# A change to a kernel

A Trainium2 kernel in Tile for eight cores. Each change is traced through the code before it is run; then its result is given, and at the end why.

## The inputs

From the reference program:

~~~python
D_MODEL = 1024
BATCH = 1
SEQ = 1024
DEPTH = 1
DEC_BATCH = 1
DEC_SEQ = 256
PAST_LEN = 128
N_META = 16
ATTN_WIDTH = 512
HYENA_WIDTH = D_MODEL - ATTN_WIDTH
N_HEADS = 4
QK_NOPE = 128
QK_ROPE = 64
V_HEAD = ATTN_WIDTH // N_HEADS
Q_LORA = 256
KV_LORA = 128
ROPE_BASE = 10000.0
Q_BLOCK = 128
HYENA_ORDER = 2
SHORT_CONV = 3
FILTER_EMB = 33
FILTER_BANDS = (FILTER_EMB - 1) // 2
FILTER_HIDDEN = 64
N_FILTERS = HYENA_ORDER * 2 * HYENA_WIDTH
DECAY_TARGET = 1e-2
FAST_DECAY_PCT = 0.3
SLOW_DECAY_PCT = 1.5
D_FF = 4 * D_MODEL
NORM_EPS = 1e-6
IN_COLS = Q_LORA + KV_LORA + QK_ROPE + (HYENA_ORDER + 1) * HYENA_WIDTH
kernel_name = "hymba_mla_hyena_encoder"
~~~

The reference program's inputs, by name, type and shape, before any split over the cores:

~~~text
x_prompt: bfloat16 [1, 1024, 1024]
x_sample: bfloat16 [1, 256, 1024]
meta_tokens: bfloat16 [16, 1024]
pre_mix_g: bfloat16 [1, 1024]
w_in: bfloat16 [1, 1024, 1984]
q_norm_g: bfloat16 [1, 256]
w_uq: bfloat16 [1, 256, 768]
kv_norm_g: bfloat16 [1, 128]
w_ukv: bfloat16 [1, 128, 1024]
conv_w: bfloat16 [1, 3, 1536]
f_w1: bfloat16 [1, 33, 64]
f_b1: bfloat16 [1, 64]
f_freq: bfloat16 [1, 64]
f_w2: bfloat16 [1, 64, 64]
f_b2: bfloat16 [1, 64]
f_w3: bfloat16 [1, 64, 2048]
f_decay: bfloat16 [1, 2048]
hy_bias: bfloat16 [1, 2, 512]
attn_out_g: bfloat16 [1, 512]
hy_out_g: bfloat16 [1, 512]
w_o: bfloat16 [1, 1024, 1024]
post_mix_g: bfloat16 [1, 1024]
pre_mlp_g: bfloat16 [1, 1024]
w_ff1: bfloat16 [1, 1024, 4096]
w_ff2: bfloat16 [1, 4096, 1024]
post_mlp_g: bfloat16 [1, 1024]
~~~

## The kernel

This version passes the check below. Parts that the changes do not touch are left out, as marked.

~~~python
import numpy as np
from concourse import mybir
import concourse.bass as bass
from concourse.replica_groups import get_cc_xor_peer_info
F32, BF, F16 = mybir.dt.float32, mybir.dt.bfloat16, mybir.dt.float16
ACT = mybir.ActivationFunctionType
OP = mybir.AluOpType
AX = mybir.AxisListType
GROUP = [list(range(8))]
EPS = 1e-6
LP, LS = 1040, 272
TP, NTP, TS, NTS = 106, 5, 72, 2
WP, WS = TP * NTP, TS * NTS
# ... lines 14 to 158 left out
    for nm, (n, a, b) in sorted(SIZES.items(), key=lambda kv: (-(kv[1][2] - kv[1][1] >= 6), -kv[1][0])):
        if nm in INSIDE:
# ... lines 161 to 168 left out
    for nm, (host, o) in INSIDE.items():
# ... lines 170 to 174 left out
def _dft(L, T, nt, rows):
    W, H = T * nt, L // 2
# ... lines 177 to 199 left out
def _tables():
# ... lines 201 to 204 left out
    tv = np.zeros((128, 21), np.float32)
    for L, T, nt, o in ((LP, TP, NTP, 0), (LS, TS, NTS, 5)):
# ... lines 207 to 215 left out
    mats = np.concatenate([eye, -eye, fold, dup], 1).astype(np.float16)
    inv = 1.0 / (10000.0 ** (np.arange(0, 64, 2) / 64.0))
    rope = np.zeros((8, 128, 176), np.float32)
    for r in range(8):
        pos = np.concatenate([16 + 128 * r + np.arange(128), 16 + 32 * r + np.arange(32), np.arange(16)])
        ang = pos[None, :] * inv[:, None]
        c, s = np.cos(ang), np.sin(ang)
        rope[r] = np.concatenate([c, c, -s, s], 0)
# ... lines 224 to 229 stand in the diff
    d_dp = nc.inline_tensor(_dft(LP, TP, NTP, 112), name="dft_p")
    d_ds = nc.inline_tensor(np.ascontiguousarray(_dft(LS, TS, NTS, 80).transpose(1, 0, 2, 3)), name="dft_s")
    d_feats = nc.inline_tensor(feats_np, name="feats_c")
    d_tv = nc.inline_tensor(tv_np, name="tv_c")
# ... lines 234 to 240 stand in the diff
    es = ExitStack()
    with es:
        es.enter_context(nc.allow_non_contiguous_dma(reason="strips"))
        es.enter_context(nc.allow_low_precision(reason="16-bit operands"))
        es.enter_context(tc.manual_schedule(engines={mybir.EngineType.PE, mybir.EngineType.Activation, mybir.EngineType.DVE, mybir.EngineType.Pool, mybir.EngineType.SP}))
        cst = es.enter_context(tc.sbuf_pool(name="cst", bufs=1))
        rot = es.enter_context(tc.sbuf_pool(name="rot", bufs=2))
        rot_ln = es.enter_context(tc.sbuf_pool(name="rotln", bufs=2))
        rl = es.enter_context(tc.sbuf_pool(name="rl", bufs=3))
        ps1 = es.enter_context(tc.psum_pool(name="ps1", bufs=4))
        ps2 = es.enter_context(tc.psum_pool(name="ps2", bufs=2))
# ... lines 252 to 254 left out
        def TL(shape, dt, name, first=True):
            if name in made:
                return made[name]
            n = (2 if dt != F32 else 4) * int(np.prod(shape[1:]))
            assert n <= SIZES[name][0], (name, n)
# ... lines 260 to 268 stand in the diff
            tc.add_manual_dep(inst.ins, other.ins.name, SYNC_DEP, reason="load order")
        def bulk(out, in_, gate=None):
            i_ = sync.dma_start(out=out, in_=in_)
            if len(chain) >= 3:
                after(i_, chain[-3])
            if gate is not None:
                after(i_, gate)
            chain.append(i_)
            return i_
        mats = cst.tile([128, 512], F16, name="mats")
        I16, NI16, FM, DUP = (mats[:, 128 * i:128 * (i + 1)] for i in range(4))
        ones = cst.tile([128, 512], BF, name="ones")
# ... lines 281 to 283 left out
        xo1 = TL([128, 1024], BF, name="xo1")
        xo2 = TL([48, 1024], BF, name="xo2")
        vecF = TL([3, 128], BF, name="vecF")
        vecA = TL([8, 128], BF, name="vecA")
        vecK = TL([3, 128], BF, name="vecK")
        vecB = TL([11, 128], BF, name="vecB")
        vecC = TL([32, 128], BF, name="vecC")
        tv = TL([128, 21], F32, name="tv")
        ft = TL([33, 2, WP + WS], F16, name="ft")
        fw1 = TL([33, 64], BF, name="fw1")
        fw2 = TL([128, 128], BF, name="fw2")
        fw3 = TL([128, 4, 64], BF, name="fw3")
        dcr = TL([1, 4, 64], BF, name="dcr")
        wc = TL([128, 8, 512], BF, name="wc")
        rope = TL([128, 176], F32, name="rope")
        wu = TL([128, 8, 3, 64], BF, name="wu")
        vrow = {}
        def rows(q, tile_, base, lst):
            rowi = 0
            for nm, n in lst:
                q.dma_start(out=tile_[rowi:rowi + n, :], in_=ins[nm][0].rearrange("(k p) -> k p", p=128))
                vrow[nm] = base + rowi
                rowi += n
        sync.dma_start(out=xo1[:], in_=ins["x_prompt"][0, :, :])
        act.dma_start(out=mats[:], in_=d_mats[:, :])
        rows(act, vecA, 0, (("pre_mix_g", 8),))
# ... lines 310 to 347 stand in the diff
            b_ = bank()
            mm(b_[:, 0:n], src[:, :], I16[0:n, 0:n])
            dve.tensor_copy(dst, b_[:, 0:n])
        def V(nm, i=0, n=1):
            return vt[:, vrow[nm] + i:vrow[nm] + i + n]
        def warm(n):
            b_ = bank()
            for _ in range(n):
                mm(b_[:, :], ones[:, 0:128], ones[:, :])
        def colnorm(dst, sq_parts, n, dim):
            b_ = bank()
            for i, sp in enumerate(sq_parts):
                mm(b_[:, 0:n], ones[:, 0:128], sp, start=i == 0, stop=i == len(sq_parts) - 1)
            ms = rot_ln.tile([128, 176], F32, name="lg")
            act.activation(ms[:, 0:n], b_[:, 0:n], ACT.Ln, scale=1.0 / dim, bias=epsT[:, 0:1])
            act.activation(dst, ms[:, 0:n], ACT.Exp, scale=-0.5)
        def rstd(dst, src, P, dim):
            ms = rot.tile([128, 1], F32, name="ms")
            act.activation(ms[0:P, :], src, ACT.Ln, scale=1.0 / dim, bias=epsT[0:P, 0:1])
            act.activation(dst, ms[0:P, :], ACT.Exp, scale=-0.5)
        def adv(gen, n=1):
            for _ in range(n):
                if next(gen, gen) is gen:
# ... lines 371 to 383 stand in the diff
                    nd = need.get(id(g_))
# ... lines 385 to 402 stand in the diff
                    continue
                if out[0] == "need":
                    need[id(g_)] = out[1]
                    continue
# ... lines 407 to 427 stand in the diff
        kva = TL([128, 8, 2, 160], F16, name="kva")
        for lo, hi in ((0, 2), (1042, 1046), (1318, 1320)):
            dve.memset(aT[:, :, lo:hi], 0.0)
        CF = WP + WS
        MAGIC = 12582912.0
# ... lines 433 to 441 stand in the diff
            act.activation(junk[0:P, :], xt[0:P, :], ACT.Square, accum_out=ss[0:P, :])
            rs = rot.tile([128, 1], F32, name="rs")
            rstd(rs[0:P, :], ss[0:P, :], P, 1024)
            return rs
        def xscale(xt, P, c0, rs):
            dg = rot.tile([128, 128], F16, name="dg")
            dve.tensor_scalar(dg[0:P, 0:P], I16[0:P, 0:P], rs[0:P, :], None, OP.mult)
            for kk in range(2):
# ... lines 450 to 497 stand in the diff
                mm(ck[:, m * 176:(m + 1) * 176], wc[:, k, 256 + m * 128:384 + m * 128], aown[:, k, :], start=k == 0, stop=k == 7)
        pieces = []
        for lo in (0, 337):
            b = bank()
            mm(b[:, 0:337], fw2[:, :], hid1[:, lo:lo + 337])
# ... lines 503 to 558 stand in the diff
            for hf in (0, 4):
                bulk(w1[k][:, hf:hf + 4, :], ins["w_ff1"][0, hf * 128:(hf + 4) * 128, 512 * k:512 * (k + 1)].rearrange("(k p) c -> p k c", p=128), gate=gate)
        xA, xB = TL([128, 512], BF, name="xA"), TL([128, 512], BF, name="xB")
        xS = TL([128, 256], BF, name="xS")
        gmP, glP = TL([128, 512], BF, name="gmP"), TL([128, 512], BF, name="glP")
        gmS, glS = TL([128, 256], BF, name="gmS"), TL([128, 256], BF, name="glS")
        def late_rows():
# ... lines 566 to 570 left out
            for j in range(4):
                for tl, nm in ((gmS, "post_mix_g"), (glS, "post_mlp_g")):
                    sync.dma_start(out=tl[32 * j:32 * (j + 1), :], in_=ins[nm][:, 256 * j:256 * (j + 1)].to_broadcast([32, 256]))
                sync.dma_start(out=xS[32 * j:32 * (j + 1), :], in_=ins["x_sample"][0, :, 256 * j:256 * (j + 1)])
        KP = TL([128, 2, 2, WP], F32, name="KP")
        KS = TL([128, 2, 2, WS], F32, name="KS")
        cbs = {}
# ... lines 578 to 590 stand in the diff
                eng.memset(tq[0:1, 0, 0, o_, 1, :], 0.0)
            sd = TL([T, 2, 2, nt, 2, 64], F16, name="sd%d" % L)
            cb = TL([T, 4, nt, 2, 64], F16, name="cb%d" % L)
            for ab in range(2):
                f_, g_ = tq[:, ab, :, :, 0, :], tq[:, ab, :, :, 1, :]
                eng.tensor_tensor(sd[:, 0, ab], f_, g_, OP.add)
                eng.tensor_tensor(sd[:, 1, ab], f_, g_, OP.subtract)
            fl = lambda a: a.rearrange("p i o c -> p (i o c)")
            for ty in range(2):
                eng.tensor_tensor(fl(cb[:, 2 * ty]), fl(sd[:, ty, 0]), fl(sd[:, ty, 1]), OP.add if ty == 0 else OP.subtract)
                eng.tensor_tensor(fl(cb[:, 2 * ty + 1]), fl(sd[:, ty, 0]), fl(sd[:, ty, 1]), OP.subtract if ty == 0 else OP.add)
            cbs[L] = cb
            yield 0.0, (("dve", 3.0),) if nt > 2 else (("pool", 4.0),), key
        def get(nch):
            return dbl()[:] if nch == 2 else bank()[:].unsqueeze(1)
        def spectra(o_, T, nt, W, D, K, L):
            yield "need", "cb%d" % L
            cb = cbs[L]
            nch = 2 if W > 512 else 1
            cw_ = W // nch
            for ri in range(2):
                t = get(nch)
                for c in range(nch):
                    for i in range(nt):
                        mm(t[0:64, c, 0:cw_], cb[:, 2 * ri, i, o_, :], D[0:T, ri, i, c * cw_:(c + 1) * cw_], start=i == 0, stop=i == nt - 1)
                        mm(t[64:128, c, 0:cw_], cb[:, 2 * ri + 1, i, o_, :], D[0:T, 2 + ri, i, c * cw_:(c + 1) * cw_], start=i == 0, stop=i == nt - 1)
                act.mul(K[:, o_, ri, :].rearrange("p (c w) -> p c w", c=nch), t[:, 0:nch, 0:cw_], 1.0 / L)
                pool.tensor_scalar(K[0:64, o_, ri, 0:1], K[0:64, o_, ri, 0:1], 0.5, None, OP.mult)
                busy("act", 0.65 if nch == 2 else 0.35)
                yield 0.27 * nt if nch == 2 else 0.15, (), ("K%s%d" % ("p" if nch == 2 else "s", o_) if ri else None)
        qa = TL([128, 4, 160], F16, name="qa")
        qr = TL([128, 4, 160], F16, name="qr")
        def queries():
# ... lines 624 to 662 left out
        Z = TL([128, 3, CU], F16, name="Z")
        pool.memset(Z[:, :, 0:1], 0.0)
        pool.memset(Z[:, :, CU - 1:CU], 0.0)
        def uproj(g):
            t = dbl()
            for c in range(2):
                w_ = 266
                for k in range(8):
                    a0 = 1 + c * w_
                    mm(t[0:64, c, 0:w_], wu[:, k, g, :], aT[:, k, a0:a0 + w_], start=k == 0, stop=k == 7)
                    b0 = 1043 - c * w_
                    mm(t[64:128, c, 0:w_], wu[:, k, g, :], aT[:, k, b0:b0 - w_:-1], start=k == 0, stop=k == 7)
            act.copy(U[:, g, 0:532].rearrange("p (c w) -> p c w", c=2), t[:, :, 0:266])
            yield 2.2, (("act", 0.7),)
            b = bank()
            for k in range(8):
                mm(b[0:64, 0:146], wu[:, k, g, :], aT[:, k, SB_:SB_ + 146], start=k == 0, stop=k == 7)
                b0 = SB_ + 274
# ... lines 681 to 686 stand in the diff
                    mm(t[:, c, 0:265], dgc[:, 3 * j + g, :], U[:, g, 265 * c + j:265 * c + j + 265], start=j == 0, stop=j == 2)
            dve.tensor_copy(Z[:, g, 1:1 + WP].rearrange("p (c w) -> p c w", c=2), t[:, :, 0:265])
            pool.memset(Z[64:128, g, 1:2], 0.0)
            yield 0.85, (("dve", 0.7),), "zp%d" % g
            b = bank()
            for j in range(3):
                mm(b[:, 0:WS], dgc[:, 3 * j + g, :], U[:, g, SOFF + j:SOFF + j + WS], start=j == 0, stop=j == 2)
            dve.tensor_copy(Z[:, g, SOFF + 1:SOFF + 1 + WS], b[:, 0:WS])
            pool.memset(Z[64:128, g, SOFF + 1:SOFF + 2], 0.0)
            yield 0.25, (("dve", 0.3),), "zs%d" % g
        def hyena(T, nt, W, D, K, base, sfx):
# ... lines 698 to 702 left out
            for o_ in range(2):
                gate = Z[:, o_, base:base + W]
# ... lines 705 to 740 left out
                for c in range(nch):
                    sl = slice(c * cw_, (c + 1) * cw_)
                    for i in range(nt):
                        st, sp = i == 0, i == nt - 1
                        mm(t[0:64, c, 0:cw_], YT[:, 0, i, 0:64], D[0:T, 0, i, sl], start=st, stop=False)
                        mm(t[64:128, c, 0:cw_], YT[:, 0, i, 64:128], D[0:T, 4, i, sl], start=st, stop=False)
                    for i in range(nt):
                        st, sp = i == 0, i == nt - 1
# ... lines 749 to 767 left out
            P, L = (128, LP) if nch == 2 else (32, LS)
            hsd = hsds[sfx]
            b = bank()
            for S in range(8):
                t0 = 16 + P * S
                c0 = t0 if S < 4 else W - 1 - L + t0
# ... lines 774 to 781 left out
        def attention():
# ... lines 783 to 791 left out
            sm = TL([128, 5, 8], F32, name="sm")
# ... lines 793 to 798 left out
            def keys(j0):
                b = bank()
                for j in range(j0, min(10, j0 + 4)):
                    src = kva[:, j, 0, 0:128] if j < 8 else kss[:, (j - 8) * 128:(j - 7) * 128]
                    mm(b[:, (j - j0) * 128:(j - j0 + 1) * 128], src, I16)
                n = min(10, j0 + 4) - j0
                (act.copy if j0 != 4 else dve.tensor_copy)(kvK[:, j0:j0 + n, :].rearrange("p j c -> p (j c)"), b[:, 0:n * 128])
# ... lines 806 to 812 stand in the diff
                    b = bank()
                    mm(b[:], qa[:, h, 0:128], kva[:, 4 * c:4 * c + 4, 0, 0:128], start=True, stop=False)
                    mm(b[:], qr[:, h, 0:128], kva[:, 4 * c:4 * c + 4, 1, 0:128], start=False, stop=True)
                    dve.tensor_reduce(sm[:, h, c:c + 1], b[:], AX.X, OP.max)
                    sc_[h].append(b)
                dve.tensor_scalar(sm[:, h, 0:1], sm[:, h, 0:1], sm[:, h, 1:2], mxm[:, h:h + 1], OP.max, OP.max)
                dve.tensor_scalar(sm[:, h, 1:2], sm[:, h, 0:1], -SCL, None, OP.mult)
                Pt = TL([128, 1040], F16, name="Pt%d" % (h % 2))
                for c in range(2):
# ... lines 822 to 833 stand in the diff
                        mm(b[:, j * 128:(j + 1) * 128], Pt[:, (4 * c + j) * 128:(4 * c + j + 1) * 128], dg[:])
                    (act.copy if c else dve.tensor_copy)(PT[:, 4 * c:4 * c + 4, h, :], b[:].rearrange("p (j q) -> p j q", j=4))
                b = bank()
                mm(b[0:16, 0:128], Pt[:, 1024:1040], dg[:])
                dve.tensor_copy(PTm[:, h, :], b[0:16, 0:128])
            def head(h):
                yield "need", ("att" if h < 2 else "tr%d" % (h - 2))
# ... lines 841 to 851 stand in the diff
            keys(4)
            yield 0.25, (("dve", 0.6),)
            keys(8)
            yield 0.25, (("act", 0.7),)
# ... lines 856 to 877 left out
            dg = rot.tile([128, 128], F16, name="dga")
# ... lines 879 to 909 left out
                dve.scalar_tensor_tensor(mx[:, h, :], oS[:, h, :], V("attn_out_g", h), ro[:], OP.mult, OP.mult)
            yield 0.4, (("act", 0.6), ("dve", 1.2)), "mx"
        def mixhalf():
            yield "need", "mx"
            for nm, P, c0, n in GR:
                mixb[nm] = bank()
                for k in range(4):
                    for j in range(128 // P):
                        mm(mixb[nm][P * j:P * (j + 1), 0:n], mx[:, k, c0:c0 + P], wo[:, k, j * n:(j + 1) * n], start=k == 0, stop=False)
                yield 1.0, ()
        GR = (("A", 64, 0, 512), ("B", 64, 64, 512), ("S", 32, 128, 256))
# ... lines 921 to 929 stand in the diff
                yield "need", key
            load_w1(0)
            load_w1(1)
            late_rows()
            for k in (2, 3, 4):
                load_w1(k)
            yield 0.0, ()
# ... lines 937 to 945 stand in the diff
        def hys():
            yield from hyena(TS, NTS, WS, dsm, KS, SOFF + 1, "s")
            yield "need", "hsdp"
            send("s")
            yield 0.0, ()
        def then(*gens):
            for g_ in gens:
                yield from g_
        def guarded(key, gen):
            yield "need", key
            yield from gen
        def at(t, gen):
            yield "at", t
# ... lines 959 to 981 stand in the diff
            st = rot.tile([128, 2], F32, name="hst")
            hq = act.activation(junk[0:P], hrcs[sfx][:], ACT.Square, accum_out=st[0:P, 0:1])
            hst.append(st)
        for k in (5, 6, 7):
# ... lines 986 to 990 left out
        for (P, c0, hrc), st in zip(((128, 0, hrcs["p"]), (32, 128, hrcs["s"])), hst):
            rstd(st[0:P, 1:2], st[0:P, 0:1], P, 512)
            dg = rot.tile([128, 128], F16, name="hdg")
# ... lines 994 to 1017 left out
        for nm, P, c0, n in GR:
            proj(lambda k: wo[:, k, :], mx, range(4, 8), P, c0, n, mixb[nm], 0, 7)
        for nm, P, c0, n in GR:
            ssq[nm] = square(mixb[nm][:, 0:n], n)
            yg[nm] = TL([128, n], F32, name="yg" + nm)
            dve.tensor_tensor(yg[nm][:], mixb[nm][:, 0:n], (gmS if nm == "S" else gmP)[:], OP.mult)
        for nm, P, c0, n in GR:
# ... lines 1025 to 1028 left out
        for nm, P, c0, n in GR:
            hbf[nm] = TL([128, n], BF, name="hb" + nm)
            dve.scalar_tensor_tensor(hbf[nm][:], yg[nm][:], rs_[nm][:, 0:1], xg[nm][:], OP.mult, OP.add)
        for nm, P, c0, n in GR:
            nt = n // 128
# ... lines 1034 to 1061 left out
        for step, lo in enumerate(range(0, 32, 3)):
# ... lines 1063 to 1084 left out
            dve.scalar_tensor_tensor(zgs[nm][:], ys[nm][:, 0:n], qv[nm], (glS if nm == "S" else glP)[:], OP.mult, OP.mult)
            yield
        def emit(cc, gi, nm, P, c0, n):
# ... lines 1088 to 1092 left out
            o_ = TL([128, n], BF, name="oSm" if nm == "S" else "o" + nm)
            dve.scalar_tensor_tensor(o_[:], zgs[nm][:], rs[:, 0:1], hres[nm][:], OP.mult, OP.add)
            for arm in tc.SwitchCoreId([mybir.EngineType.Pool], n=128):
                r = arm.logical % 8
                to = get_cc_xor_peer_info(arm.logical, r, node_id_4=arm.node_id_4)
                cc.remote_dma(gat[nm][:, r, :], o_[:], remote_sem=cc.sems[gi], pid=to.peer_pid,
                              routing_id=to.peer_routing_id, dma_engine_mask=to.peer_dma_mask)
                if r == 0:
                    tot = sum(bin(get_cc_xor_peer_info(arm.logical ^ q, q, node_id_4=arm.node_id_4).peer_dma_mask).count("1") for q in range(8))
                    cc.wait_inc(cc.sems[gi], tot, acquire=[gat[nm][:]])
        def store(nm, P, c0, n):
            for j in range(128 // P):
                if nm == "S":
                    dst = outs[1][0].rearrange("(r t) (j c) -> j t r c", r=8, j=4)[j]
                else:
                    dst = outs[0][0].rearrange("(r ab t) (j c) -> ab j t r c", r=8, ab=2, j=2)[0 if nm == "A" else 1, j]
                (act if j % 2 and nm == "S" else sync).dma_start(out=dst, in_=gat[nm][P * j:P * (j + 1), :, :])
        with tc.collective(replica_groups=GROUP, shared_outs=[gat[nm][:] for nm in ("A", "B", "S")], sems=3) as cc:
# ... lines 1111 to 1119 left out
        for g_ in GR:
            store(*g_)
~~~

## The check

Each version is built for the chip and then run in the instruction-level simulator with its race detector on. The run must end, and the outputs must be finite and agree with the reference within bounds. A version can fail by a data race, a semaphore race, a deadlock, NaN or inf, wrong values, a read of memory that it has not written, or a refusal by the build. The simulator fills memory that was never written with NaN and refuses most reads of bytes that still belong to an earlier tile. Tile gives a tile its slot at its first write; tiles of one tag take their slots in the order in which the code first writes them, while other ready work may be reordered; a deadlock over slots is found when the kernel is built.

## Change 1, to the kernel above

~~~diff
--- before.py
+++ after.py
@@ -224,6 +224,84 @@
     q = np.arange(128)
     pats = np.concatenate([(q[:, None] % m == q[None, :] % m) for m in (64, 32)], 1).astype(np.float32)
     return feats, tv, mats, rope, pats
+def _span(a):
+    (ps, pn), rest = a.ap[0], a.ap[1:]
+    p0, f0 = divmod(a.offset, ps) if ps else (0, a.offset)
+    lo = f0 + sum(min(0, st * (n - 1)) for st, n in rest)
+    hi = f0 + sum(max(0, st * (n - 1)) for st, n in rest) + 1
+    return p0, p0 + pn, lo, hi
+class _Model:
+    def __init__(self):
+        self.clk = {"pe": 0.0, "act": 0.0, "dve": 0.0, "pool": 0.0}
+        self.writes, self.reads, self.avail, self.slots = {}, {}, {}, {}
+        self.last = 0.0
+    def slot(self, kind, n, name):
+        q = self.slots.setdefault(kind, [])
+        if len(q) >= n:
+            self.avail[name] = self.released(q[-n])
+        q.append(name)
+    def released(self, name):
+        return max([r[4] for r in self.reads.get(name, [])] + [w[4] for w in self.writes.get(name, [])] + [0.0])
+    def free(self, kind, n):
+        q = self.slots.get(kind, [])
+        return self.released(q[-n]) if len(q) >= n else 0.0
+    def land(self, a, t):
+        self.writes.setdefault(a.name, []).append((*_span(a), t, "dma"))
+    def run(self, eng, outs, ins, cost):
+        t = self.clk[eng]
+        for group, tables in ((ins, (self.writes,)), (outs, (self.writes, self.reads))):
+            for a in group:
+                p0, p1, lo, hi = _span(a)
+                t = max(t, self.avail.get(a.name, 0.0))
+                for table in tables:
+                    for q0, q1, l2, h2, e, who in table.get(a.name, ()):
+                        if q0 < p1 and p0 < q1 and l2 < hi and lo < h2:
+                            t = max(t, e + (0.0 if who == eng == "pe" else 0.06 if who == eng else 0.13))
+        end = t + cost
+        self.clk[eng] = end
+        for a in ins:
+            self.reads.setdefault(a.name, []).append((*_span(a), end, eng))
+        for a in outs:
+            sp = _span(a)
+            inside = lambda r: sp[0] <= r[0] and r[1] <= sp[1] and sp[2] <= r[2] and r[3] <= sp[3]
+            for table in (self.writes, self.reads):
+                table[a.name] = [r for r in table.get(a.name, ()) if not inside(r)]
+            self.writes[a.name].append((*sp, end, eng))
+        if eng != "pe":
+            self.last = max(self.last, end)
+        return end
+class _Engine:
+    MODELLED = {"matmul", "activation", "copy", "mul", "tensor_copy", "tensor_tensor", "tensor_scalar", "scalar_tensor_tensor", "tensor_reduce", "reciprocal", "memset"}
+    def __init__(self, real, name, model):
+        self.real, self.nm, self.model = real, name, model
+    def __getattr__(self, op):
+        f = getattr(self.real, op)
+        if op not in self.MODELLED:
+            return f
+        def call(*args, **kw):
+            aps = [a for a in args if isinstance(a, bass.AP)]
+            outs, ins = aps[:1], aps[1:]
+            for k_, a in kw.items():
+                if isinstance(a, bass.AP):
+                    (outs if k_ in ("out", "accum_out") else ins).append(a)
+            cols = int(np.prod([n for st, n in outs[0].ap[1:]])) if op != "tensor_reduce" else int(np.prod([n for st, n in ins[0].ap[1:]]))
+            if self.nm == "pe":
+                rate = 2000.0
+                if outs[0].ap[0][1] <= 32:
+                    rate *= 4
+                elif outs[0].ap[0][1] <= 64 or ins[0].ap[0][1] <= 64:
+                    rate *= 2
+                cost = max(cols, 32) / rate * (4 if ins[0].dtype == F32 else 1)
+            elif self.nm == "act":
+                cost = (0.05 if op in ("copy", "mul") else 0.16) + 0.00083 * cols + (0.09 if len(outs) > 1 else 0)
+            else:
+                wide = any(a.dtype == F32 for a in outs + ins if a.ap[1:] and int(np.prod([n for st, n in a.ap[1:]])) > 1)
+                cost = 0.06 + cols * (0.00105 if wide else 0.00053)
+                if self.nm == "pool":
+                    cost = 0.1 + cols * 0.0014
+            self.model.run(self.nm, outs, ins, cost)
+            return f(*args, **kw)
+        return call
 def kernel(tc, ins, outs):
     nc = tc.nc
     feats_np, tv_np, mats_np, rope_np, pats_np = _tables()
@@ -234,7 +312,9 @@
     d_mats = nc.inline_tensor(mats_np, name="mats_c")
     d_rope = nc.inline_tensor(rope_np, name="rope_c")
     d_pats = nc.inline_tensor(pats_np, name="pats_c")
-    sync, act, dve, pool, pe = nc.sync, nc.scalar, nc.vector, nc.gpsimd, nc.tensor
+    sync = nc.sync
+    model = _Model()
+    act, dve, pool, pe = (_Engine(e, n_, model) for e, n_ in ((nc.scalar, "act"), (nc.vector, "dve"), (nc.gpsimd, "pool"), (nc.tensor, "pe")))
     def mm(out, lhsT, rhs, start=True, stop=True, skip=False):
         return pe.matmul(out, lhsT, rhs, start=start, stop=stop, skip_group_check=skip)
     from contextlib import ExitStack
@@ -260,9 +340,13 @@
             made[name] = big.tile(shape, dt, name=name, tag=name, offset=offs[name])
             return made[name]
         def bank():
-            return ps1.tile([128, 512], F32, name="bk", tag="bk")
+            t = ps1.tile([128, 512], F32, name="bk", tag="bk")
+            model.slot("b", 4, t[:].name)
+            return t
         def dbl():
-            return ps2.tile([128, 2, 512], F32, name="db", tag="db")
+            t = ps2.tile([128, 2, 512], F32, name="db", tag="db")
+            model.slot("d", 2, t[:].name)
+            return t
         SYNC_DEP = mybir.DependencyInfo(mybir.DependencyClass.Sync, mybir.DependencyReason.DATA)
         chain = []
         def after(inst, other):
@@ -310,38 +394,38 @@
         sync.dma_start(out=xo2[0:32, :], in_=ins["x_sample"][0, :, :])
         sync.dma_start(out=xo2[32:48, :], in_=ins["meta_tokens"][:, :])
         dve.memset(fw2[:], 0.0)
-        for hf in (0, 4):
+        def load_wc(hf):
             sync.dma_start(out=wc[:, hf:hf + 4, 0:448], in_=ins["w_in"][0, hf * 128:(hf + 4) * 128, 0:448].rearrange("(k p) c -> p k c", p=128))
+        load_wc(0)
         pid = sync.partition_id()
         sync.dma_start(out=dcr[:], in_=ins["f_decay"][:, :].rearrange("k (q c) -> k q c", q=4)[:, :, bass.ds(pid * 64, 64)])
         def load_wu(g):
             sync.dma_start(out=wu[:, :, g, :],
                            in_=ins["w_in"][0, :, 448 + 512 * g:448 + 512 * (g + 1)].rearrange("(k p) c -> p k c", p=128)[:, :, bass.ds(pid * 64, 64)])
         load_wu(2)
-        for hf in (0, 64):
-            sync.dma_start(out=fw3[hf:hf + 64, :, :],
-                           in_=ins["f_w3"][0].rearrange("k (q c) -> k q c", q=4)[:, :, bass.ds(pid * 64, 64)])
-        cw = ins["conv_w"][0].rearrange("j (g c) -> j g c", g=3)
-        vrow["conv"] = 11
-        sync.dma_start(out=vecB[0:9, 0:64], in_=ins["conv_w"][0].rearrange("j (g c) -> (j g) c", g=3)[:, bass.ds(pid * 64, 64)])
-        for j in range(3):
-            sync.dma_start(out=vecB[3 * j:3 * j + 3, 64:128], in_=cw[2 - j, :, bass.ds(pid * 64, 64)])
-        sync.dma_start(out=vecB[9:11, :].rearrange("o (r c) -> o r c", r=2), in_=ins["hy_bias"][0].unsqueeze(1).to_broadcast([2, 2, 64]))
-        vrow["hyb"] = 20
-        sync.dma_start(out=rope[:], in_=d_rope[bass.ds(pid, 1), :, :].rearrange("a p c -> (a p) c"))
-        for g in (0, 1):
-            load_wu(g)
+        load_wc(4)
+        vrow["conv"], vrow["hyb"] = 11, 20
+        def strips(gate):
+            cw = ins["conv_w"][0].rearrange("j (g c) -> j g c", g=3)
+            after(sync.dma_start(out=vecB[0:9, 0:64], in_=ins["conv_w"][0].rearrange("j (g c) -> (j g) c", g=3)[:, bass.ds(pid * 64, 64)]), gate)
+            for j in range(3):
+                sync.dma_start(out=vecB[3 * j:3 * j + 3, 64:128], in_=cw[2 - j, :, bass.ds(pid * 64, 64)])
+            sync.dma_start(out=vecB[9:11, :].rearrange("o (r c) -> o r c", r=2), in_=ins["hy_bias"][0].unsqueeze(1).to_broadcast([2, 2, 64]))
+            load_wu(0)
+            for hf in (0, 64):
+                sync.dma_start(out=fw3[hf:hf + 64, :, :],
+                               in_=ins["f_w3"][0].rearrange("k (q c) -> k q c", q=4)[:, :, bass.ds(pid * 64, 64)])
+            load_wu(1)
+            sync.dma_start(out=rope[:], in_=d_rope[bass.ds(pid, 1), :, :].rearrange("a p c -> (a p) c"))
         def pool_loads():
+            pool.dma_start(out=tv[:], in_=d_tv[:, :])
             pool.dma_start(out=fw1[:], in_=ins["f_w1"][0])
-            pool.dma_start(out=ft[:], in_=d_feats[:, :, :])
             for i, nm in enumerate(("f_b1", "f_freq", "f_b2")):
                 pool.dma_start(out=vecF[i:i + 1, :].rearrange("p (r c) -> p r c", r=2), in_=ins[nm][:, :].unsqueeze(1).to_broadcast([1, 2, 64]))
+            pool.dma_start(out=ft[:], in_=d_feats[:, :, :])
             for hf in (0, 64):
                 pool.dma_start(out=fw2[hf:hf + 64, hf:hf + 64], in_=ins["f_w2"][0])
-            pool.dma_start(out=tv[:], in_=d_tv[:, :])
-            pool.dma_start(out=vecK[0:2, :], in_=ins["q_norm_g"][0].rearrange("(k p) -> k p", p=128))
-            pool.dma_start(out=vecK[2:3, :], in_=ins["kv_norm_g"][0].rearrange("(k p) -> k p", p=128))
-            vrow["q_norm_g"], vrow["kv_norm_g"] = 8, 10
+        vrow["q_norm_g"], vrow["kv_norm_g"] = 8, 10
         vt = cst.tile([128, 64], F32, name="vt")
         vtF = cst.tile([128, 4], F32, name="vtF")
         def flip(dst, src, n):
@@ -371,13 +455,17 @@
                     return False
             return True
         streams = []
-        clock = {"pe": 13.2, "act": 13.5, "dve": 13.5, "pool": 14.0}
         flags = {}
         def busy(eng, d):
-            clock[eng] = max(clock[eng], clock["pe"]) + d
+            pass
+        kinds = {}
+        def uses(kind, gen):
+            kinds[id(gen)] = kind
+            return gen
         def run_streams():
             ready = {}
             need = {}
+            clk = model.clk
             while streams:
                 best = None
                 for g_ in streams:
@@ -385,18 +473,21 @@
                     if nd is not None and nd not in flags:
                         continue
                     r = max(ready.get(id(g_), 0.0), flags.get(nd, 0.0) if nd is not None else 0.0)
-                    if r <= clock["pe"]:
+                    for kd in kinds.get(id(g_), ""):
+                        r = max(r, model.free(kd, 4 if kd == "b" else 2) + 0.13)
+                    if r <= clk["pe"] + 0.15:
                         best = (r, g_)
                         break
                     if best is None or r < best[0]:
                         best = (r, g_)
                 r, g_ = best
-                if r > clock["pe"]:
-                    gap = r - clock["pe"]
-                    if gap > 0.8:
-                        warm(int((gap - 0.4) / 0.27))
-                    clock["pe"] = r
+                if r > clk["pe"]:
+                    gap = r - clk["pe"]
+                    if gap > 1.0:
+                        warm(int((gap - 0.5) / 0.27))
+                    clk["pe"] = max(clk["pe"], r)
                 need.pop(id(g_), None)
+                model.last = 0.0
                 out = next(g_, None)
                 if out is None:
                     streams.remove(g_)
@@ -407,21 +498,16 @@
                 if out[0] == "at":
                     ready[id(g_)] = out[1]
                     continue
-                clock["pe"] += out[0]
-                end = clock["pe"]
-                for eng, d in out[1]:
-                    clock[eng] = max(clock[eng], end) + d
-                    end = clock[eng] + 0.1
-                ready[id(g_)] = end + 0.1
+                end = max(model.last, clk["pe"] if out[0] else 0.0) + 0.13
+                ready[id(g_)] = model.last + 0.13
                 if len(out) > 2 and out[2]:
-                    flags[out[2]] = end + 0.1
+                    flags[out[2]] = end
         TABLES = "natural_log_exp_and_others"
         act.preload_act_table_set(TABLES)
         scr = cst.tile([128, 8, 8], BF, name="scr")
         with tc.collective(replica_groups=GROUP, shared_outs=[scr[:]], sems=1) as cc:
             n0 = cc.remote_dma_broadcast_einops(scr[:], ones[:, 0:8], remote_sem=cc.sems[0], repeat="R p c -> S p R c")
             cc.wait_inc(cc.sems[0], n0, acquire=[scr[:]])
-        pool_loads()
         warm(8)
         aown = TL([128, 8, 176], F16, name="aown")
         aT = TL([128, 8, 1320], F16, name="aT")
@@ -433,9 +519,12 @@
         fpar = cst.tile([128, 3], F32, name="fpar")
         fy = TL([128, CF], F32, name="fy")
         fr = TL([128, CF], F32, name="fr")
+        for tl_, tm in ((xo1, 1.7), (xo2, 3.0), (vecA, 2.4), (mats, 2.0), (wc, 6.7), (dcr, 5.0)):
+            model.land(tl_[:], tm)
         ec = es.enter_context(ExitStack())
         aTp, aTs = aT[:, :, 18:1042], aT[:, :, SB_ + 17:SB_ + 273]
-        cc = ec.enter_context(tc.collective(replica_groups=GROUP, shared_outs=[aTp, aTs, kva[:]], sems=2))
+        cc = ec.enter_context(tc.collective(replica_groups=GROUP, shared_outs=[aTp, aTs, kva[:]], sems=3))
+        pool_loads()
         def xnorm(xt, P):
             junk = rot.tile([128, 1024], BF, name="junk")
             ss = rot.tile([128, 1], F32, name="ss")
@@ -450,48 +539,55 @@
                 b = bank()
                 for k in range(4):
                     mm(b[:, k * P:(k + 1) * P], xt[0:P, (kk * 4 + k) * 128:(kk * 4 + k + 1) * 128], dg[0:P, 0:P])
-                dve.tensor_tensor(aown[:, kk * 4:kk * 4 + 4, c0:c0 + P], b[:, 0:4 * P].rearrange("p (k t) -> p k t", k=4),
-                                  V("pre_mix_g", kk * 4, 4).unsqueeze(2).to_broadcast([128, 4, P]), OP.mult)
+                i_ = dve.tensor_tensor(aown[:, kk * 4:kk * 4 + 4, c0:c0 + P], b[:, 0:4 * P].rearrange("p (k t) -> p k t", k=4),
+                                       V("pre_mix_g", kk * 4, 4).unsqueeze(2).to_broadcast([128, 4, P]), OP.mult)
+            return i_
         rsP = xnorm(xo1, 128)
         flip(vt[:, 0:8], vecA, 8)
         xscale(xo1, 128, 0, rsP)
         n1 = cc.remote_dma_broadcast_einops(aTp, aown[:, :, 0:128], remote_sem=cc.sems[0], repeat="R p k t -> S p k (R t)")
         rsS = xnorm(xo2, 48)
+        own = xscale(xo2, 48, 128, rsS)
+        n2 = cc.remote_dma_broadcast_einops(aTs, aown[:, :, 128:160], remote_sem=cc.sems[1], repeat="R p k t -> S p k (R t)")
+        pool.tensor_copy(wc[:, :, 448:480], wc[:, :, 416:448])
+        pool.tensor_copy(wc[:, :, 480:512], wc[:, :, 384:416])
+        for i, (nm, n_) in enumerate((("q_norm_g", 2), ("kv_norm_g", 1))):
+            pool.dma_start(out=vecK[2 * i:2 * i + n_, :], in_=ins[nm][0].rearrange("(k p) -> k p", p=128))
+        strips(own)
+        def wrap_in(pieces, bias):
+            for pt, lo, n in pieces:
+                act.activation(fy[:, lo:lo + n], pt, ACT.Identity, scale=fpar[:, 0:1], bias=bias)
+        def wrap():
+            dve.tensor_scalar(fr[:], fy[:], MAGIC, MAGIC, OP.add, OP.subtract)
+            dve.tensor_tensor(fy[:], fy[:], fr[:], OP.subtract)
+        adc = TL([128, 256], F32, name="adc")
+        dcP = TL([TP, NTP, 2, 256], F16, name="dcP")
+        dcS = TL([TS, NTS, 2, 256], F16, name="dcS")
+        def decay(dst, T, o, i):
+            for ab in range(2):
+                bias = tv[0:T, 14 + o + i:15 + o + i] if ab else 0.0
+                act.activation(dst[:, i, ab, :], adc[0:T, :], ACT.Exp, scale=tv[0:T, 7 * ab + o + i:7 * ab + o + i + 1], bias=bias)
+        b = bank()
+        mm(b[:, 0:256], ones[0:1, 0:128], dcr[:].rearrange("a q c -> a (q c)"))
+        act.activation(adc[:], b[:, 0:256], ACT.Abs)
+        decay(dcP, TP, 0, 0)
+        decay(dcP, TP, 0, 1)
         flip(vtF[:, 0:3], vecF, 3)
+        dve.tensor_scalar(fpar[:, 0:1], vtF[:, 1:2], 1.0 / (2 * np.pi), None, OP.mult)
+        dve.tensor_scalar(fpar[:, 1:3], vtF[:, 0:3:2], fpar[:, 0:1], None, OP.mult)
         pieces = []
         for lo in (0, 337):
             b = bank()
             mm(b[0:64, 0:337], fw1[:, :], ft[:, 0, lo:lo + 337])
             mm(b[64:128, 0:337], fw1[:, :], ft[:, 1, lo:lo + 337])
             pieces.append((b[:, 0:337], lo, 337))
-        xscale(xo2, 48, 128, rsS)
-        n2 = cc.remote_dma_broadcast_einops(aTs, aown[:, :, 128:160], remote_sem=cc.sems[0], repeat="R p k t -> S p k (R t)")
-        pool.tensor_copy(wc[:, :, 448:480], wc[:, :, 416:448])
-        pool.tensor_copy(wc[:, :, 480:512], wc[:, :, 384:416])
-        def wrap_in(pieces, bias):
-            for pt, lo, n in pieces:
-                act.activation(fy[:, lo:lo + n], pt, ACT.Identity, scale=fpar[:, 0:1], bias=bias)
-        def wrap():
-            dve.tensor_scalar(fr[:], fy[:], MAGIC, MAGIC, OP.add, OP.subtract)
-            dve.tensor_tensor(fy[:], fy[:], fr[:], OP.subtract)
-        dve.tensor_scalar(fpar[:, 0:1], vtF[:, 1:2], 1.0 / (2 * np.pi), None, OP.mult)
-        dve.tensor_scalar(fpar[:, 1:3], vtF[:, 0:3:2], fpar[:, 0:1], None, OP.mult)
         wrap_in(pieces, fpar[:, 1:2])
         wrap()
         dve.tensor_copy(aT[:, :, 2:18], aown[:, :, 160:176])
         dve.tensor_copy(aT[:, :, SB_ + 1:SB_ + 17], aown[:, :, 160:176])
-        b = bank()
-        mm(b[:, 0:256], ones[0:1, 0:128], dcr[:].rearrange("a q c -> a (q c)"))
-        adc = TL([128, 256], F32, name="adc")
-        act.activation(adc[:], b[:, 0:256], ACT.Abs)
+        decay(dcP, TP, 0, 2)
         hid1 = TL([128, CF], F16, name="hid1")
         act.activation(hid1[:], fy[:], ACT.Sin, scale=6.283184)
-        dcP = TL([TP, NTP, 2, 256], F16, name="dcP")
-        dcS = TL([TS, NTS, 2, 256], F16, name="dcS")
-        def decay(dst, T, o, i):
-            for ab in range(2):
-                bias = tv[0:T, 14 + o + i:15 + o + i] if ab else 0.0
-                act.activation(dst[:, i, ab, :], adc[0:T, :], ACT.Exp, scale=tv[0:T, 7 * ab + o + i:7 * ab + o + i + 1], bias=bias)
         ck = bank()
         for m in range(2):
             for k in range(8):
@@ -503,56 +599,80 @@
             pieces.append((b[:, 0:337], lo, 337))
         wrap_in(pieces, fpar[:, 2:3])
         wrap()
-        hid2 = TL([128, CF], F16, name="hid2")
-        act.activation(hid2[:], fy[:], ACT.Sin, scale=6.283184)
-        act.preload_act_table_set(TABLES)
         cq = bank()
         for m in range(2):
             for k in range(8):
                 mm(cq[:, m * 160:(m + 1) * 160], wc[:, k, m * 128:(m + 1) * 128], aown[:, k, 0:160], start=k == 0, stop=k == 7)
+        hid2 = TL([128, CF], F16, name="hid2")
+        act.activation(hid2[:], fy[:], ACT.Sin, scale=6.283184)
+        act.preload_act_table_set(TABLES)
         sq2 = TL([128, 176], BF, name="sq2")
         act.activation(sq2[:], ck[:, 0:176], ACT.Square)
-        flip(vt[:, 8:11], vecK, 3)
-        flip(vt[:, 11:22], vecB, 11)
-        dgc = TL([128, 9, 128], F16, name="dgc")
-        dgb = TL([128, 2, 128], F16, name="dgb")
+        sq1 = TL([128, 2, 160], BF, name="sq1")
+        act.activation(sq1[:].rearrange("p m t -> p (m t)"), cq[:, 0:320], ACT.Square)
+        cc.wait_inc(cc.sems[0], n1, acquire=[aTp])
+        cc.wait_inc(cc.sems[1], n2, acquire=[aTs])
         rq = TL([128, 160], F32, name="rq")
         rk = TL([128, 176], F32, name="rk")
         kvo = TL([128, 2, 176], F16, name="kvo")
-        colnorm(rk[:], [sq2[:]], 176, 128)
-        dve.tensor_tensor(kvo[:, 1, :], ck[:, 176:352], rope[:], OP.mult)
-        k_done = dve.scalar_tensor_tensor(kvo[:, 0, :], ck[:, 0:176], V("kv_norm_g"), rk[:], OP.mult, OP.mult)
-        n3 = cc.remote_dma_broadcast_einops(kva[:], kvo[:, :, 0:160], remote_sem=cc.sems[1], repeat="R p a t -> S p R a t")
-        sq1 = TL([128, 2, 160], BF, name="sq1")
-        act.activation(sq1[:].rearrange("p m t -> p (m t)"), cq[:, 0:320], ACT.Square)
-        colnorm(rq[:], [sq1[:, 0, :], sq1[:, 1, :]], 160, 256)
-        for q in (2, 5, 8, 0, 3, 6, 1, 4, 7):
-            dve.tensor_scalar(dgc[:, q, :], I16, V("conv", q), None, OP.mult)
         cqn = TL([128, 2, 160], F16, name="cqn")
-        for m in range(2):
-            dve.scalar_tensor_tensor(cqn[:, m, :], cq[:, m * 160:(m + 1) * 160], V("q_norm_g", m), rq[:], OP.mult, OP.mult)
-        for o_ in range(2):
-            dve.tensor_scalar(dgb[:, o_, :], I16, V("hyb", o_), None, OP.mult)
-        rows(pool, vecC, 22, (("attn_out_g", 4), ("hy_out_g", 4), ("post_mix_g", 8), ("pre_mlp_g", 8), ("post_mlp_g", 8)))
+        dgc = TL([128, 9, 128], F16, name="dgc")
+        dgb = TL([128, 2, 128], F16, name="dgb")
         pats = cst.tile([128, 256], F32, name="pats")
-        pool.dma_start(out=pats[:], in_=d_pats[:, :])
-        cc.wait_inc(cc.sems[0], n1 + n2, acquire=[aTp, aTs])
-        cc.wait_inc(cc.sems[1], n3, acquire=[kva[:]])
-        ec.close()
+        def latents():
+            yield "at", 15.2
+            flip(vt[:, 8:11], vecK, 3)
+            flip(vt[:, 11:22], vecB, 11)
+            for q in (2, 5, 8):
+                dve.tensor_scalar(dgc[:, q, :], I16, V("conv", q), None, OP.mult)
+            yield 0.1, (), "dgc2"
+            colnorm(rk[:], [sq2[:]], 176, 128)
+            dve.tensor_tensor(kvo[:, 1, :], ck[:, 176:352], rope[:], OP.mult)
+            colnorm(rq[:], [sq1[:, 0, :], sq1[:, 1, :]], 160, 256)
+            k_done = dve.scalar_tensor_tensor(kvo[:, 0, :], ck[:, 0:176], V("kv_norm_g"), rk[:], OP.mult, OP.mult)
+            n3 = cc.remote_dma_broadcast_einops(kva[:], kvo[:, :, 0:160], remote_sem=cc.sems[2], repeat="R p a t -> S p R a t")
+            loads(k_done)
+            for m in range(2):
+                dve.scalar_tensor_tensor(cqn[:, m, :], cq[:, m * 160:(m + 1) * 160], V("q_norm_g", m), rq[:], OP.mult, OP.mult)
+            yield 0.1, (), "cqn"
+            decay(dcP, TP, 0, 3)
+            decay(dcP, TP, 0, 4)
+            yield 0.0, (), "decP"
+            for q in (0, 3, 6, 1, 4, 7):
+                dve.tensor_scalar(dgc[:, q, :], I16, V("conv", q), None, OP.mult)
+            for o_ in range(2):
+                dve.tensor_scalar(dgb[:, o_, :], I16, V("hyb", o_), None, OP.mult)
+            yield 0.0, (), "dgc0"
+            flags["dgc1"] = flags["dgc0"]
+            rows(pool, vecC, 22, (("attn_out_g", 4), ("hy_out_g", 4), ("post_mix_g", 8), ("pre_mlp_g", 8), ("post_mlp_g", 8)))
+            pool.dma_start(out=pats[:], in_=d_pats[:, :])
+            for i in range(2):
+                decay(dcS, TS, 5, i)
+            yield 0.0, (), "decS"
+            yield "at", 21.0
+            cc.wait_inc(cc.sems[2], n3, acquire=[kva[:]])
+            ec.close()
+            e2x.append(es.enter_context(ExitStack()))
+            e2x.append(e2x[0].enter_context(cs))
+            yield 0.0, (), "E1"
+        e2x = []
         dp = TL([112, 6, NTP, WP], F16, name="dp")
         dsm = TL([80, 6, NTS, WS], F16, name="dsm")
         wq = TL([128, 2, 768], BF, name="wq")
         wkv = TL([128, 1024], BF, name="wkv")
-        bulk(wq[:], ins["w_uq"][0].rearrange("(k p) c -> p k c", p=128), gate=k_done)
-        bulk(wkv[:], ins["w_ukv"][0])
-        for q in (0, 2, 1, 3):
-            bulk(dp[:, q], d_dp[q])
-        bulk(dsm[:], d_ds[:, :, :, :])
-        for q in (4, 5):
-            bulk(dp[:, q], d_dp[q])
         wo = TL([128, 8, 1024], BF, name="wo")
-        for k in range(0, 8, 2):
-            bulk(wo[:, k:k + 2, :], ins["w_o"][0, k * 128:(k + 2) * 128, :].rearrange("(k p) c -> p k c", p=128))
+        def loads(gate):
+            bulk(dp[:, 0], d_dp[0], gate=gate)
+            bulk(dp[:, 2], d_dp[2])
+            bulk(wq[:], ins["w_uq"][0].rearrange("(k p) c -> p k c", p=128))
+            bulk(wkv[:], ins["w_ukv"][0])
+            for q in (1, 3):
+                bulk(dp[:, q], d_dp[q])
+            bulk(dsm[:], d_ds[:, :, :, :])
+            for q in (4, 5):
+                bulk(dp[:, q], d_dp[q])
+            for k in range(0, 8, 2):
+                bulk(wo[:, k:k + 2, :], ins["w_o"][0, k * 128:(k + 2) * 128, :].rearrange("(k p) c -> p k c", p=128))
         w1 = [None] * 8
         def load_w1(k, gate=None):
             w1[k] = TL([128, 8, 512], BF, name="w1_%d" % k)
@@ -578,13 +698,17 @@
         def taps(nm, dcs, T, nt, off, do, L, key):
             tap = TL([T, 2, nt, 256], F16, name=nm)
             for i in range(nt):
-                decay(dcs, T, do, i)
+                if nt == 2 and i == 0:
+                    yield "need", "decS"
+                if nt > 2 and i == 3:
+                    yield "need", "decP"
                 t = dbl()
                 for ab in range(2):
                     mm(t[0:T, ab, 0:256], hid2[64 * ab:64 * ab + 64, off + T * i:off + T * (i + 1)],
                        fw3[64 * ab:64 * ab + 64, :, :].rearrange("k q c -> k (q c)"))
                 dve.tensor_tensor(tap[:, :, i, :], t[0:T, :, 0:256], dcs[:, i], OP.mult)
-                yield 0.2, (("act", 0.9), ("dve", 0.65))
+                model.last = 0.0
+                yield 0.2, ()
             eng = dve if nt > 2 else pool
             tq = tap[:].rearrange("p ab i (o d c) -> p ab i o d c", o=2, d=2)
             for o_ in range(2):
@@ -681,6 +805,7 @@
                 mm(b[64:128, 0:146], wu[:, k, g, :], aT[:, k, b0:b0 - 146:-1], start=k == 0, stop=k == 7)
             dve.tensor_copy(U[:, g, 532:678], b[:, 0:146])
             yield 0.6, (("dve", 0.3),)
+            yield "need", "dgc%d" % g
             t = dbl()
             for c in range(2):
                 for j in range(3):
@@ -806,7 +931,7 @@
                 if j0 == 8:
                     mm(b[0:16, 256:384], kvo[:, 0, 160:176], I16)
                     act.copy(kvM[:], b[0:16, 256:384])
-            Pts, sc_ = {}, {}
+            Pts, sc_, dgs = {}, {}, {}
             def scores(h):
                 sc_[h] = []
                 for c in range(2):
@@ -822,12 +947,14 @@
                     act.activation(Pt[:, 512 * c:512 * (c + 1)], sc_[h][c][:], ACT.Exp, scale=SCL, bias=sm[:, h, 1:2], accum_out=sm[:, h, 2 + c:3 + c])
                 act.activation(Pt[:, 1024:1040], smeta[:, h, :], ACT.Exp, scale=SCL, bias=sm[:, h, 1:2], accum_out=sm[:, h, 4:5])
                 Pts[h] = Pt
+            def norms(h):
+                dve.tensor_scalar(sm[:, h, 2:3], sm[:, h, 2:3], sm[:, h, 3:4], sm[:, h, 4:5], OP.add, OP.add)
+                dve.reciprocal(sm[:, h, 5:6], sm[:, h, 2:3])
+                dgs[h] = rl.tile([128, 128], F16, name="dga")
+                dve.tensor_scalar(dgs[h][:], I16, sm[:, h, 5:6], None, OP.mult)
             def trans(h):
                 Pt = Pts[h]
-                dve.tensor_scalar(sm[:, h, 2:3], sm[:, h, 2:3], sm[:, h, 3:4], sm[:, h, 4:5], OP.add, OP.add)
-                dve.reciprocal(sm[:, h, 5:6], sm[:, h, 2:3])
-                dg = rot.tile([128, 128], F16, name="dga")
-                dve.tensor_scalar(dg[:], I16, sm[:, h, 5:6], None, OP.mult)
+                dg = dgs[h]
                 for c in range(2):
                     b = bank()
                     for j in range(4):
@@ -841,11 +968,13 @@
                 scores(h)
                 busy("dve", 1.3)
                 yield 1.05, (("act", 1.7),), "sc%d" % h
+                norms(h)
+                yield 0.0, ()
                 trans(h)
                 busy("act", 0.6)
                 yield 0.65, (("dve", 1.0),), "tr%d" % h
             for h in range(4):
-                streams.append(head(h))
+                streams.append(uses("b", head(h)))
             yield 0.1, (("dve", 0.4),), "att"
             keys(0)
             yield 0.25, (("act", 0.6),)
@@ -921,9 +1050,11 @@
         args_p = (TP, NTP, WP, dp, KP, LP)
         args_s = (TS, NTS, WS, dsm, KS, LS)
         def att_all():
-            yield "at", 18.5
+            yield "need", "cqn"
+            yield "at", 20.5
+            yield from queries()
+            yield "need", "E1"
             flip(vt[:, 22:54], vecC, 32)
-            yield from queries()
             yield from attention()
         def weights():
             for key in ("zs0", "zs1", "zs2", "cb%d" % LS):
@@ -937,9 +1068,12 @@
         cs = tc.collective(replica_groups=GROUP, shared_outs=[hrcs["p"][:], hrcs["s"][:]], sems=2)
         sends = {}
         def send(sfx):
+            e2 = e2x[1]
             sends[sfx] = e2.remote_dma_broadcast_einops(hrcs[sfx][:], hsds[sfx][:], remote_sem=e2.sems[0 if sfx == "p" else 1],
                                                         rearrange="R p S c -> S p R c")
         def hyp():
+            yield "need", "cqn"
+            yield "at", 21.0
             yield from hyena(TP, NTP, WP, dp, KP, 1, "p")
             send("p")
             yield 0.0, ()
@@ -959,23 +1093,23 @@
             yield from gen
         streams.extend([
             weights(),
-            uproj(2),
-            then(taps("tapP", dcP, TP, NTP, 0, 0, LP, "cb%d" % LP), taps("tapS", dcS, TS, NTS, WP, 5, LS, "cb%d" % LS)),
-            at(24.5, spectra(0, *args_p)),
-            hyp(),
-            uproj(0),
-            then(spectra(1, *args_p), uproj(1)),
-            hys(),
-            at(26.5, then(spectra(0, *args_s), spectra(1, *args_s))),
-            att_all(),
+            at(12.6, uproj(2)),
+            latents(),
+            at(15.0, uses("d", then(taps("tapP", dcP, TP, NTP, 0, 0, LP, "cb%d" % LP), taps("tapS", dcS, TS, NTS, WP, 5, LS, "cb%d" % LS)))),
+            uses("d", spectra(0, *args_p)),
+            uses("d", hyp()),
+            at(15.0, uproj(0)),
+            then(at(15.0, uproj(1)), uses("d", spectra(1, *args_p))),
+            uses("b", hys()),
+            uses("b", at(26.5, then(spectra(0, *args_s), spectra(1, *args_s)))),
+            uses("b", att_all()),
             mixhalf(),
         ])
-        e2x = es.enter_context(ExitStack())
-        e2 = e2x.enter_context(cs)
         run_streams()
+        e2 = e2x[1]
         e2.wait_inc(e2.sems[0], sends["p"], acquire=[hrcs["p"][:]])
         e2.wait_inc(e2.sems[1], sends["s"], acquire=[hrcs["s"][:]])
-        e2x.close()
+        e2x[0].close()
         hst = []
         for P, sfx in ((128, "p"), (32, "s")):
             junk = TL([128, 8, 64], BF, name="hj" + sfx)
~~~

### Trace

1. The hunks in order.
   - `_span`, `_Model` and `_Engine` are added, and four engine handles become wrappers. `bank`/`dbl` log each tile.
   - Loads are reordered: `wc` in two parts, `strips(own)` on SP, `pool_loads` with `tv` first, `vecK` later.
   - `run_streams` takes its times from the model.
   - The second collective has 3 semaphores (n1, n2, n3 on 0, 1, 2). Decays of `dcP` 0 to 2 move ahead of the Sine work.
   - A new stream `latents` holds flips, `colnorm`, `kvo`, the n3 send, `loads`, `dgc`, `dgb`, later decays, the n3 wait, `ec.close()` and the entry of `cs`.
   - `taps`, `uproj`, `att_all` and `hyp` gain needs. Heads gain `norms` with an `rl` tile `dga`. The stream list and the `e2x` handling change.

2. Does the wrapper alter any instruction? `call` computes a cost, then runs `return f(*args, **kw)` with the same arguments. Operations outside `MODELLED`, such as `dma_start` and `preload_act_table_set`, go straight through. The return value is kept, so `own` and `k_done` are instructions that `after` can take. The model decides only the order of tracing; data dependencies are still drawn from the real accesses.

3. Loads against first readers.
   - `decay(dcP, TP, 0, 0)` reads `tv` and `adc`. `pool_loads()` is traced earlier and begins with `tv`; `adc` is written by the Abs from `dcr`, which SP loads early.
   - `flip(vtF..., vecF, 3)` comes after the `vecF` DMAs. `fw1` and `ft` precede the first feature matmuls.
   - `vecK` is loaded on Pool and `vecB`, `rope`, `fw3` and `wu` 0 and 1 by `strips(own)`, all before `run_streams()`, so before `latents`, `taps` and `uproj`.
   - Can SP stall on `own`? `own` needs `xo2`, `mats` and `vecA`, which are issued earlier or on ACT. None of them sits behind the gate.

4. PSUM bank tiles (4 slots). Before the streams the tiles are `ck`, two pieces, `cq`. The pieces are consumed by `wrap_in` before `cq` is written. On entry `ck` and `cq` are still live, so two slots are free. `uproj(2)` at 12.6 writes one bank and copies it in the same step. `latents` then takes one for each flip and each `colnorm`, each with its reader traced at once. Would the fifth tile have to take the slot of `ck`, whose last read comes later? The old text has `ck`, two pieces, `cq`, then `flip(vt[:, 8:11], vecK, 3)` ahead of the `kvo` reads of `ck`. That passing order needs a fifth tile beside live `ck` and `cq`, so a slot released by a piece serves. Two live tiles plus one temporary fit in four. `warm` also takes one tile and nothing reads it, so it releases when its matmuls end.

5. `dbl` tiles: 2 slots of 2 banks plus 4 single banks make 8 banks, as before. `taps` and printed `spectra` take and consume a tile between yields, and the added `yield "need"` lines stand before `t = dbl()`, so no slot is held over a new block.

6. Flags, first trips.
   - `uproj(2)` stops at `yield "need", "dgc2"`, set by the first step of `latents` after q = 2, 5, 8. `uproj(0)` needs `dgc0`, set after the other six and both `dgb`. `dgc1` is copied when `latents` resumes from that yield, with `dgc0` already in the dictionary.
   - `taps` P runs i = 0, 1, 2 with decays made before the streams. At i = 3 it needs `decP`, whose decays 3 and 4 are then traced. For S, i = 0 needs `decS`, and both decays precede it.
   - `latents` itself has only `at` times, so it always advances and no circle of needs arises.

7. Is the activation table right? Decays 0 to 2 (Exp) stand before the first Sin. Between the two Sin calls only Identity runs on ACT in the printed text. After the second Sin comes `act.preload_act_table_set(TABLES)`, then Square, Ln and Exp.

8. Semaphores of the second collective. n1 goes to `cc.sems[0]` with `wait_inc(cc.sems[0], n1)`, n2 to `sems[1]`, n3 to `sems[2]`. No wait can be met by another transfer's increments. Pool waits for n1 and n2 before it sends n3. Each core's n1 and n2 sends precede that wait, so cores do not wait in a circle. `uproj` reads `aT`, whose acquire is traced before the streams. The meta-token columns 2 to 18 of `aT` lie outside `aTp` (18 to 1042).

9. Is `kva` read before its acquire? `att_all` does `queries()` first and then `yield "need", "E1"`, set after the n3 wait and `ec.close()`. The body of `queries` is left out; its printed tiles are `qa` and `qr`, and the printed readers of `kva` are in `attention`, after E1. `vecC` is loaded before E1, and its flip follows.

10. `loads(k_done)` is traced within `latents` before `cqn`. `queries` and `hyp` need `cqn`; `spectra` needs `cb`, which lies behind `decP`. So the reads of `dp`, `dsm` and `wq` follow their DMAs. `dgb` is written before `dgc0`, ahead of the gate rows `zp0` and `zp1`.

11. `send` uses `e2x[1]`. It is filled by the step that yields E1, at 21.0. `hyp` also starts at 21.0 and must run both orders of the transform before its `send`; `latents` stands earlier in the list. `hys` needs `hsdp` first. So the entry is filled before either send. `e2x[0].close()` after the two waits closes the collective.

12. Heads: `norms(h)` writes `dgs[h]` in pool `rl` (3 slots) and `trans(h)` reads it. Head 2 needs `tr0` and head 3 `tr1`, so at most two are live. The growth is 3 × 256 B per partition. Score banks are consumed within their step.

13. One doubt remains: `dcP` is first written earlier than before, and the table of offsets and lifetimes is left out. `adc` was already written while `fy` was live; for `dcP` the printed lines show no overlap.

14. Forecast: no fault follows from the printed lines. The riskiest new access is the early read of `aT` and the later read of `kva` around an open collective, closed by the separate `wait_inc` lines and the E1 need. A pass is expected, with some doubt over `dcP` placement.

Verdict before the run: it passes the check (chance of passing: 69 in 100).

### Result

The version passed the check.

## Why change 1 passed

A near version read memory that it had not written, or went out of bounds:

~~~text
concourse.bass_interp.WorkerFailure: Worker process crashed during simulation: 1 (exit code 1), 2 (exit code 1), 3 (exit code 1), 4 (exit code 1), 5 (exit code 1), 6 (exit code 1), 7 (exit code 1), 8 (exit code 1)
Worker 1 raised RuntimeError: Attempt to read data for sbuf tensor dcP_249 (id: 45) accessed memory that's uninitialized
(The other workers' errors are in this exception's `raised`, and on stderr.)
~~~

From that version to this one:

~~~diff
--- before.py
+++ after.py
@@ -638,4 +638,5 @@
             decay(dcP, TP, 0, 3)
             decay(dcP, TP, 0, 4)
+            yield 0.0, (), "decP"
             for q in (0, 3, 6, 1, 4, 7):
                 dve.tensor_scalar(dgc[:, q, :], I16, V("conv", q), None, OP.mult)
@@ -648,4 +649,5 @@
             for i in range(2):
                 decay(dcS, TS, 5, i)
+            yield 0.0, (), "decS"
             yield "at", 21.0
             cc.wait_inc(cc.sems[2], n3, acquire=[kva[:]])
@@ -697,4 +699,8 @@
             tap = TL([T, 2, nt, 256], F16, name=nm)
             for i in range(nt):
+                if nt == 2 and i == 0:
+                    yield "need", "decS"
+                if nt > 2 and i == 3:
+                    yield "need", "decP"
                 t = dbl()
                 for ab in range(2):
@@ -1048,6 +1054,6 @@
             yield "at", 20.5
             yield from queries()
+            yield "need", "E1"
             flip(vt[:, 22:54], vecC, 32)
-            yield "need", "E1"
             yield from attention()
         def weights():
@@ -1067,4 +1073,5 @@
                                                         rearrange="R p S c -> S p R c")
         def hyp():
+            yield "need", "cqn"
             yield "at", 21.0
             yield from hyena(TP, NTP, WP, dp, KP, 1, "p")
~~~

Tile draws a dependency from the order in which the code is traced, so a decay must be traced before the `tensor_tensor` in `taps` that reads its slice. Change 1 moves decays 3 and 4 of `dcP`, and both of `dcS`, out of `taps` into `latents`, a different stream. The order between the two streams comes from the model's clock, which gives no guarantee.

In the passing version `taps` stops at `yield "need", "decP"` when `i == 3`, and at `yield "need", "decS"` for the short length. `run_streams` skips a stream whose need is not in `flags`, and `latents` sets each flag only in the step that has traced the decays. Slices 0 to 2 are written before the streams start.

The near version lacks those needs and flags. Its message, a read of uninitialized memory in `dcP_249`, fits `dcs[:, i]` at `i` = 3 being traced ahead of `decay(dcP, TP, 0, 3)`. The message does not name the instructions, but the printed code leaves that pair: slices 0 to 2 are written before the streams, decays 3 and 4 are traced in one step of `latents`, and `taps` reads slice 3 before slice 4. No wait could then order the read after the write. `dcS` stood open in the same way, but the message printed names only `dcP`. The rule comes from the code and the message.

On a chip. No chip run of this version is shown, and a pass in the simulator leaves that open.

The trace in hindsight. The forecast was right. Step 6 decided it: it found that `taps` needs `decP` at i = 3 and `decS` at i = 0, and that the decays precede both flags. Step 14 named other accesses as the riskiest, "the early read of `aT` and the later read of `kva`"; the near version broke at `dcP`.

False: step 8's "Pool waits for n1 and n2 before it sends n3". By default `cc.wait_inc` executes nothing and holds no engine; it is later work, such as the accesses to `aTp` and `aTs`, that waits. The conclusion that the cores do not wait in a circle survives. Also false: step 2's "The model decides only the order of tracing". It also sets how many filler matmuls are traced, through `warm(int((gap - 0.5) / 0.27))`; nothing reads their result. Step 11's "So the entry is filled before either send" came true, but it rests on the modelled clock, since no printed need of `E1` stands before either send.

Step 9 rested on the left-out body of `queries`, step 13 on the left-out offset table. The pass settles both doubts for the simulator.

To carry over. When a change moves a buffer's writes into another stream whose place is chosen by a modelled clock, check for each slice that a need and its flag force the write to be traced before the read.
